# A change to a kernel

A Trainium2 kernel in Tile. Each change is traced through the code before it is run; then its result is given, and at the end why.

## The inputs

From the reference program:

~~~python
D_MODEL = 1024
BATCH = 1
SEQ = 512
DEPTH = 2
GRID_W = 64
CTX_LEN = 256
GLA_HEADS = 4
GLA_DK = 48
GLA_DV = 96
GLA_RANK = 16
GLA_TAU = 16.0
GLA_CHUNK = 64
SWA_HEADS = 6
SWA_KV_HEADS = 2
HEAD_DIM = 64
WINDOW = 128
Q_BLOCK = 128
ROPE_BASE = 10000.0
POOL_WINDOWS = (2, 4, 8, 16)
POOL_GROUP = 64
D_FF = 2816
CONV_W = 3
EPS = 1e-6
NEG_INF = -1e30
GLA_QK = GLA_HEADS * GLA_DK
GLA_V = GLA_HEADS * GLA_DV
SWA_Q = SWA_HEADS * HEAD_DIM
SWA_KV = SWA_KV_HEADS * HEAD_DIM
POOL_W = len(POOL_WINDOWS) * POOL_GROUP
MIX_W = GLA_V + SWA_Q + POOL_W
IN_SPLITS = (GLA_QK, GLA_QK, GLA_V, GLA_V, GLA_RANK, GLA_RANK, SWA_Q, SWA_KV, SWA_KV, POOL_W)
IN_W = GLA_QK * 2 + GLA_V * 2 + GLA_RANK * 2 + SWA_Q + SWA_KV * 2 + POOL_W
kernel_name = 'hybrid_gla_swa_pool_prefix_dit'
F32 = jnp.float32
_drawn_inputs = setup_inputs
def setup_inputs(seed: int = 0) -> dict:
    key = jax.random.key(seed)
    ks = jax.random.split(key, 24)
    D = D_MODEL
    nrm = lambda k, shape: jax.random.normal(k, shape, F32)
    return {
        'x': nrm(ks[0], (BATCH, SEQ, D)),
        'c': nrm(ks[1], (BATCH, D)),
        'ctx': nrm(ks[2], (BATCH, CTX_LEN, D)),
        'c_ctx': nrm(ks[3], (D,)),
        'w_ada': nrm(ks[4], (DEPTH, D, 6 * D)) * (0.5 * D ** -0.5),
        'b_ada': nrm(ks[5], (DEPTH, 6 * D)) * 0.02,
        'norm1_g': 1.0 + 0.02 * nrm(ks[6], (DEPTH, D)),
        'w_in': nrm(ks[7], (DEPTH, D, IN_W)) * D ** -0.5,
        'gla_w_dec': nrm(ks[8], (DEPTH, 2, GLA_RANK, GLA_QK)) * GLA_RANK ** -0.5,
        'gla_b_dec': nrm(ks[9], (DEPTH, 2, GLA_QK)) * 0.1,
        'gla_norm_g': 1.0 + 0.02 * nrm(ks[10], (DEPTH, GLA_DV)),
        'q_norm_g': 1.0 + 0.02 * nrm(ks[11], (DEPTH, HEAD_DIM)),
        'k_norm_g': 1.0 + 0.02 * nrm(ks[12], (DEPTH, HEAD_DIM)),
        'sink_logit': nrm(ks[13], (DEPTH, SWA_HEADS)),
        'pool_w': nrm(ks[14], (DEPTH, len(POOL_WINDOWS), POOL_GROUP, POOL_GROUP)) * POOL_GROUP ** -0.5,
        'pool_scale': 1.0 + 0.1 * nrm(ks[15], (DEPTH, POOL_W)),
        'w_out': nrm(ks[16], (DEPTH, MIX_W, D)) * MIX_W ** -0.5,
        'norm2_g': 1.0 + 0.02 * nrm(ks[17], (DEPTH, D)),
        'w_up': nrm(ks[18], (DEPTH, D, 2 * D_FF)) * D ** -0.5,
        'conv_w': nrm(ks[19], (DEPTH, CONV_W, 2 * D_FF)) * CONV_W ** -0.5,
        'conv_b': nrm(ks[20], (DEPTH, 2 * D_FF)) * 0.02,
        'w_down': nrm(ks[21], (DEPTH, D_FF, D)) * D_FF ** -0.5,
    }
def setup_inputs(seed=0):
    import zlib
    import numpy as np
    out = dict(_drawn_inputs(seed))
    spreads = {}
    factors = {'norm1_g': 7.06,
     'gla_b_dec': 7.427,
     'gla_norm_g': 8.0,
     'q_norm_g': 8.0,
     'k_norm_g': 8.0,
     'sink_logit': 8.0,
     'pool_scale': 2.859,
     'norm2_g': 6.532,
     'conv_b': 6.944}
    for name, (base, spread) in spreads.items():
        noise = np.random.default_rng([zlib.crc32(name.encode()), seed]).standard_normal(out[name].shape)
        drawn = base * np.exp(spread * noise) if base else spread * noise
        out[name] = __import__('jax').numpy.asarray(drawn.astype(out[name].dtype))
    for name, factor in factors.items():
        out[name] = (out[name] * factor).astype(out[name].dtype)
    return out
~~~

## The kernel

This version passes the check below. Parts that the changes do not touch are left out, as marked.

~~~python
from contextlib import ExitStack
import concourse.bass as bass
import concourse.tile as tile
from concourse import mybir
from concourse._compat import with_exitstack
F32 = mybir.dt.float32
F32R = mybir.dt.float32r
BF16 = mybir.dt.bfloat16
I32 = mybir.dt.int32
U8 = mybir.dt.uint8
AF = mybir.ActivationFunctionType
ALU = mybir.AluOpType
AX = mybir.AxisListType
D = 1024
KD = 8
# ... lines 16 to 21 left out
HG = 4
DK = 48
DV = 96
GQ, GK, GV, GG, ZF, AQ, AV, PU = 0, 192, 384, 768, 1152, 1184, 1696, 1824
# ... lines 26 to 32 stand in the diff
CTX = slice(513, 769)
def tok(t):
    b = 128 * t if t < 4 else 513 + 128 * (t - 4)
    return slice(b, b + 128)
# ... lines 37 to 40 left out
def trunk_kernel(ctx: ExitStack, tc: tile.TileContext, a, out, dbg=None):
    nc = tc.nc
    V, A, G, T = nc.vector, nc.scalar, nc.gpsimd, nc.tensor
    const = ctx.enter_context(tc.tile_pool(name="const", bufs=1))
    slabs = ctx.enter_context(tc.tile_pool(name="slabs", bufs=NSLAB))
    tiny = ctx.enter_context(tc.tile_pool(name="tiny", bufs=6))
    psum = ctx.enter_context(tc.tile_pool(name="psum", bufs=1, space=bass.MemoryType.PSUM))
    dram = ctx.enter_context(tc.tile_pool(name="dr", bufs=1, space=bass.MemoryType.DRAM))
    def slab(dt=F32, w=SW, name="sl"):
        return slabs.tile([128, w], dt, tag="s", name=name)
    class Ring:
        def __init__(self, pool, n, w, dt, name):
            self.t = [pool.tile([128, w], dt, name=f"{name}{i}") for i in range(n)]
            self.i = -1
# ... lines 55 to 61 stand in the diff
    tk2 = Ring(const, 2, 384, F32, "tk2")
    tdg = Ring(const, 2, 128, F32, "tdg")
    bb = Ring(psum, 2, 1024, F32, "bb")
    scp = psum.tile([128, 1024], F32, name="scp")
    msc = [psum.tile([128, 512], F32, name=f"msc{i}") for i in range(2)]
    bb3 = [bb.t[0], bb.t[1], scp]
# ... lines 68 to 72 left out
        if dbg is not None and name in dbg:
            nc.sync.dma_start(out=dbg[name], in_=ap)
    ident = const.tile([128, 128], F32, name="ident")
    nc.sync.dma_start(out=ident, in_=a["k_ident"])
    ones = const.tile([128, 128], F32, name="ones")
    V.memset(ones, 1.0)
    identb = const.tile([128, 128], BF16, name="identb")
    V.tensor_copy(identb, ident)
    bandb = const.tile([128, 2, 128], BF16, name="bandb")
    band32 = tkr()[:, 0:256]
    G.dma_start(out=band32, in_=a["k_band"])
    V.tensor_copy(bandb.rearrange("p a b -> p (a b)"), band32)
    tri = const.tile([128, 1024], U8, name="tri")
    tri32 = tkr()
    G.dma_start(out=tri32, in_=a["k_tri"])
    for i in range(2):
        V.tensor_copy(tri[:, 512 * i:512 * i + 512], tri32)
    scanm = const.tile([128, 512], F32, name="scanm")
    G.dma_start(out=scanm, in_=a["k_scan"])
    rope_c = const.tile([128, 4, 64], F32, name="rope_c")
    G.dma_start(out=rope_c, in_=a["k_cos"].rearrange("(t p) d -> p t d", p=128))
    rope_s = const.tile([128, 4, 64], F32, name="rope_s")
    G.dma_start(out=rope_s, in_=a["k_sin"].rearrange("(t p) d -> p t d", p=128))
    zbuf = [const.tile([128, 1024], F32, name=f"zbuf{i}") for i in range(1)]
# ... lines 97 to 109 left out
    xdram = dram.tile([KD, 128, XW], F32, name="xdram")
# ... lines 111 to 115 left out
        V.tensor_scalar(t.bitcast(I32), v.bitcast(I32), 1, None, op0=ALU.logical_shift_right)
        V.tensor_scalar(y.bitcast(I32), t.bitcast(I32), -1, 0x5F3759DF, op0=ALU.mult, op1=ALU.add)
        V.tensor_scalar(h, v, -0.5, None, op0=ALU.mult)
        for _ in range(3):
# ... lines 120 to 125 left out
        V.tensor_scalar(v, ss, inv_n, EPS, op0=ALU.mult, op1=ALU.add)
        return newton(v)
    nosync = mybir.DependencyInfo(mybir.DependencyClass.NoSync, mybir.DependencyReason.DATA)
    def after(inst, prev):
        def raw(x):
            return getattr(x, "ins", x)
        tc.add_manual_dep(raw(inst), raw(prev).name, nosync, reason="buffer order")
        return inst
    def transpose(out_ap, in_ap):
        T.transpose(out_ap, in_ap, ident)
    steps = []
    def step(fn, job=None):
        steps.append((job, fn))
# ... lines 139 to 154 left out
    def split(src, n=1024):
        hi, lo = whi(), wlo()
# ... lines 157 to 159 left out
    def wjob(*parts, n=1024):
        def load():
            st = wst()
            for view, src in parts:
                nc.sync.dma_start(out=view(st), in_=src)
            return split(st, n)
        return load
# ... lines 167 to 173 left out
    def kview(nk, n):
        return lambda st: st[:, 0:nk * n].rearrange("p (k n) -> p k n", k=nk)
    def rows(w, r0, nk, c0, n):
        return w[r0:r0 + 128 * nk, c0:c0 + n].rearrange("(k p) n -> p k n", p=128)
    def pairjob(w, half, c0, c1):
        if c1 == c0 + 128:
            return wjob((kview(4, 256), rows(w, 512 * half, 4, c0, 256)))
        return wjob(
            (lambda st: kview(4, 256)(st)[:, :, 0:128], rows(w, 512 * half, 4, c0, 128)),
            (lambda st: kview(4, 256)(st)[:, :, 128:256], rows(w, 512 * half, 4, c1, 128)),
        )
# ... lines 185 to 188 left out
    LATG = (slice(0, 512), LAT)
# ... lines 190 to 192 left out
    def ada_prep():
# ... lines 194 to 199 left out
        pt = msc[0][:, 0:128]
# ... lines 201 to 204 left out
    def ada_steps(l, q0, q1, ps):
        res = []
        bank = ps
        ps = ps[:, 0:256]
        def mk(kt):
            def fn(st):
                busy.add(id(bank)) if kt < KD - 1 else busy.discard(id(bank))
                for i in range(4):
                    T.matmul(ps[32 * i:32 * i + 32, :], cT[:, kt, :], st[:, 256 * i:256 * i + 256],
                             start=kt == 0, stop=kt == KD - 1, tile_position=(0, 32 * i))
                if kt == KD - 1:
                    sb = tkr()[:, 0:256]
                    V.tensor_copy(sb, ps)
                    for b in range(2):
                        transpose(ps[:, 128 * b:128 * b + 128], sb[:, 128 * b:128 * b + 128])
                    pv = ps.rearrange("p (b i s) -> p s i b", b=2, i=4)
                    for h, q in enumerate((q0, q1)):
                        for s in range(2):
                            V.tensor_tensor(modT[l][:, s, q:q + 4].rearrange("p (i b) -> p i b", b=2),
                                            pv[:, s, 2 * h:2 * h + 2],
                                            vecT[l][:, q:q + 4].rearrange("p (i b) -> p i b", b=2), op=ALU.add)
                        v, k0 = q // 8, q % 8
                        if v in (1, 4):
                            n = v // 3
                            g = vecT[l][:, 48 + 8 * n + k0:52 + 8 * n + k0]
                            for s in range(2):
                                V.scalar_tensor_tensor(amod[l][:, s, n, k0:k0 + 4], in0=modT[l][:, s, q:q + 4],
                                                       scalar=1.0, in1=g, op0=ALU.add, op1=ALU.mult)
            return fn
        for kt in range(KD):
            w = a["w_ada"][l, 128 * kt:128 * kt + 128]
            if q1 == q0 + 4:
                job = rawjob((lambda st: st, w[:, 128 * q0:128 * q0 + 1024]))
            else:
                job = rawjob((lambda st: st[:, 0:512], w[:, 128 * q0:128 * q0 + 512]),
                             (lambda st: st[:, 512:1024], w[:, 128 * q1:128 * q1 + 512]))
            res.append((job, mk(kt)))
        return res
    filler, filler1 = [], []
    def tick(n=1, f=filler):
        for _ in range(n):
            if f:
                job, fn = f.pop(0)
                step(fn, job)
    def load_vectors(l):
        st, s2 = tkr(), tkr()
        G.dma_start(out=st[0:NV, 0:128], in_=a["k_vecs"][l])
        G.dma_start(out=s2[0:66, 0:128], in_=a["k_cw"][l, 0:66])
        G.dma_start(out=s2[0:66, 128:256], in_=a["k_cw"][l, 66:132])
        pt = msc[1]
# ... lines 255 to 261 left out
        G.dma_start(out=wd, in_=a["k_wd"][l])
        G.dma_start(out=pw, in_=a["k_pw"][l])
        G.dma_start(out=gqk, in_=a["k_gqk"][l:l + 1, :].partition_broadcast(128))
        G.dma_start(out=sink, in_=a["sink_logit"][l:l + 1, :].partition_broadcast(128))
        V.tensor_scalar(nsink, sink, -1.0, None, op0=ALU.mult)
    def make_h(l, n, xs, rs, table, with_ctx=True):
# ... lines 268 to 276 left out
        for k in range(KD):
            t = slab(name="ht")
            hi = slab(F32R, name="hhi")
            lo = slab(F32R, name="hlo")
# ... lines 281 to 296 left out
    def acc_stats(acc, nt):
        pt = msc[1]
# ... lines 299 to 314 left out
    def load_x():
# ... lines 316 to 319 left out
        for t in range(6):
# ... lines 321 to 323 left out
            pt = bb3[t % 3]
# ... lines 325 to 330 left out
            V.tensor_tensor(ss[:, t:t + 1], h[:, 0:1], h[:, 1:2], op=ALU.add)
            for k in range(KD):
                (V.tensor_copy if k % 4 else A.copy)(xs[k][:, tok(t)], pt[:, 128 * k:128 * k + 128])
        st0["ss"] = ss
        st0["xs"] = xs
    def layer(l):
# ... lines 337 to 341 left out
        w_in = a["w_in"][l]
        def norm1():
# ... lines 344 to 346 left out
            for k in range(KD):
                G.dma_start(out=xdram[k], in_=st0["xs"][k][:, 0:XW])
            st0["xs"] = None
        step(norm1)
        def tm_chunk(key, ci, widths):
            def fn(hi, lo):
                ps = s[key] = bb3
                hh, hl = s["h"]
                order = [(k, t) for k in range(2) for t in toks] if ci < 3 else [(k, t) for t in toks for k in range(2)]
                for k, t in order:
# ... lines 357 to 360 left out
                    T.matmul(o, hh[kk][:, tok(t)], hi[:, 512 * k + c0:512 * k + c1], start=st, stop=False)
                    T.matmul(o, hh[kk][:, tok(t)], lo[:, 512 * k + c0:512 * k + c1], start=False, stop=False)
                    T.matmul(o, hl[kk][:, tok(t)], hi[:, 512 * k + c0:512 * k + c1], start=False, stop=sp)
            return fn
# ... lines 365 to 371 stand in the diff
            if last:
                V.memset(ssq[:, 32:48], 1.0)
            for t in toks:
                c0 = 0 if (full or t < 4) else 384
                pv = s["g1"][t // 2][:, 512 * (t % 2) + c0:512 * (t % 2) + 512]
                raw = slab(name="raw")
                A.copy(raw[:, c0:512], pv)
                sq = slab(name="qsq")
                A.activation(sq[:, c0:512], pv, func=AF.Square)
                V.tensor_reduce(ssq[:, 8 * t + c0 // 64:8 * t + 8],
                                sq[:, c0:512].rearrange("p (h d) -> p h d", d=64), axis=AX.X, op=ALU.add)
# ... lines 383 to 385 left out
            s["KT"] = [slab(F32R, name="KT") for _ in range(4)]
        step(prep_a)
        def prep_b(t):
            def fn():
                h0 = 0 if (full or t < 4) else 6
                raw = s["raw"].pop(t)
# ... lines 392 to 395 left out
                V.tensor_tensor(r3, r3, rsb, op=ALU.mult)
                G.tensor_tensor(raw[:, c0:512], raw[:, c0:512], gqk[:, c0:512], op=ALU.mult)
                y = raw
                if t < 4:
# ... lines 400 to 402 left out
                    G.tensor_tensor(m[:, 0:512].rearrange("p (h d) -> p h d", d=64), r3, sb, op=ALU.mult)
                    V.tensor_tensor(r3, r3, cb, op=ALU.mult)
                    m4 = m[:, 0:512].rearrange("p (b f i) -> p b f i", f=2, i=16)
                    r4 = raw[:, 0:512].rearrange("p (b f i) -> p b f i", f=2, i=16)
                    V.tensor_tensor(r4, r4, m4[:, :, ::-1, :], op=ALU.add)
                if h0 == 0:
# ... lines 409 to 411 left out
                    A.copy(q4[:, :, 0, :], yq)
                    V.tensor_tensor(q4[:, :, 1, :], yq, q4[:, :, 0, :].bitcast(F32), op=ALU.subtract)
                    QT = slab(F32R, name="QT")
                    for h0, nq in ((0, 4), (4, 2)):
                        pt = msc[0]
                        for h in range(nq):
                            transpose(pt[:, 128 * h:128 * h + 128],
                                      qs[:, 128 * (h0 + h):128 * (h0 + h) + 128].bitcast(F32))
                        A.copy(QT[:, 128 * h0:128 * (h0 + nq)], pt[:, 0:128 * nq])
# ... lines 421 to 424 left out
                for f in range(2):
                    A.copy(k4[:, :, f, :], yk)
                for f in range(2):
                    V.tensor_tensor(k4[:, :, 2 + f, :], yk, k4[:, :, f, :].bitcast(F32), op=ALU.subtract)
                pt = msc[0]
                for i in range(4):
                    transpose(pt[:, 128 * i:128 * i + 128], ks[:, 128 * i:128 * i + 128].bitcast(F32))
                for i in range(4):
                    (A.copy if i % 2 else V.tensor_copy)(s["KT"][i][:, 128 * t:128 * t + 128],
                                                         pt[:, 128 * i:128 * i + 128])
            return fn
        for ci in range(4):
# ... lines 437 to 452 stand in the diff
            if i not in s["mix"]:
                s["mix"][i] = slab(name="mix")
            return s["mix"][i]
        def att_loc(t):
            return list(range(max(0, t - 1), min(3, t + 1) + 1)) if t < 4 else []
        def att_score(t, j, g):
            def fn():
# ... lines 460 to 471 left out
                if loc:
                    o = scp[:, base:512]
                    r = slice(128 * loc[0], 128 * loc[0] + wl)
                    T.matmul(o, q, k0[:, r], start=True, stop=False)
                    nm = [(0, 0)] * (loc[0] < t) + [(len(loc) - 1, 1)] * (loc[-1] > t)
                    T.matmul(o, q, k1[:, r], start=False, stop=not nm)
                    for i, (b, side) in enumerate(nm):
                        T.matmul(scp[:, base + 128 * b:base + 128 * b + 128], identb, bandb[:, side, :],
                                 start=False, stop=i == len(nm) - 1)
                o = scp[:, 512:768]
                T.matmul(o, q, k0[:, 512:768], start=True, stop=False)
                T.matmul(o, q, k1[:, 512:768], start=False, stop=True)
                mx = tiny.tile([128, 1], F32, tag="mx", name="mx")
                V.tensor_reduce(mx, scp[:, base:768], axis=AX.X, op=ALU.max)
                V.tensor_scalar(negm[:, g:g + 1], mx, -0.125, nsink[:, h:h + 1], op0=ALU.mult, op1=ALU.min)
                p = slab(name="P")
                A.activation(p[:, 0:wl + 256], scp[:, base:768], func=AF.Exp, bias=negm[:, g:g + 1], scale=0.125,
                             accum_out=ls[:, g:g + 1])
                st["P"].append(p)
            return fn
        def att_value(t, j):
            def fn():
                st = s.pop(("att", t, j))
# ... lines 495 to 498 left out
                V.tensor_tensor(es, negm, sink[:, j:6:3], op=ALU.add)
                A.activation(es, es, func=AF.Exp)
                V.tensor_tensor(ls, ls, es, op=ALU.add)
# ... lines 502 to 504 left out
                for g in range(2):
                    V.tensor_scalar(P[g][:, 0:w], P[g][:, 0:w], rl[:, g:g + 1], None, op0=ALU.mult)
                    p = slab(name="PT")
                    for b0 in range(0, len(keys), 4):
                        pt = msc[0] if id(msc[1]) in busy else msc[g]
                        nb = min(4, len(keys) - b0)
                        for i in range(nb):
                            transpose(pt[:, 128 * i:128 * i + 128], P[g][:, 128 * (b0 + i):128 * (b0 + i) + 128])
                        (A.copy if g == 0 else V.tensor_copy)(p[:, 128 * b0:128 * (b0 + nb)], pt[:, 0:128 * nb])
                    PT.append(p)
# ... lines 515 to 521 stand in the diff
                    s["QT"].pop(t)
            return fn
        def fm_chunk(key, half, gr, done, ring=bb):
            def fn(hi, lo):
                if half == 0:
                    s[key] = [ring() for _ in range(2)]
                hh, hl = s["h"]
                order = [(k, m) for k in range(4) for m in range(2)] if half == 0 else \
                    [(k, m) for m in range(2) for k in range(4)]
                for k, m in order:
                    kk = 4 * half + k
                    c = 256 * k + 128 * m
                    acc3(s[key][m], hi[:, c:c + 128], lo[:, c:c + 128], hh[kk], hl[kk], gr,
                         kk == 0, kk == KD - 1)
                    if kk == KD - 1:
                        done(m, s[key][m])
            return fn
        both = (LATG, CTXPG)
        qg = both if full else (LATG,)
        kqw = XW
        qw = XW if full else 512
        def kq_job(half, c0, zcol):
            def load():
                st = wst()
                v = st[:, 0:896].rearrange("p (k n) -> p k n", k=4)
                nc.sync.dma_start(out=v[:, :, 0:192], in_=rows(w_in, 512 * half, 4, c0, 192))
                if zcol is not None:
                    nc.sync.dma_start(out=v[:, :, 192:224], in_=rows(w_in, 512 * half, 4, zcol, 32))
                hi, lo = whi(), wlo()
# ... lines 551 to 553 left out
                ih = A.copy(blk(hi, 0, 4, 0, 48), src)
                il = V.tensor_tensor(blk(lo, 0, 4, 0, 48), src, blk(hi, 0, 4, 0, 48).bitcast(F32), op=ALU.subtract)
                for x, i in ((hi, ih), (lo, il)):
                    after(G.memset(blk(x, 2 if zcol is not None else 0, 4, 48, 64).bitcast(F32), 0.0), i)
# ... lines 558 to 570 left out
        back = []
        for half in range(2):
            back.append((kq_job(half, GK, ZF), fm_chunk("kk", half, both, keep("k", kqw))))
        for half in range(2):
            back.append((kq_job(half, GQ, None), fm_chunk("qq", half, qg, keep("q", qw))))
        s["sg"] = {}
        def gate(i):
            def fn(m, ps):
                e = slab(name="sge")
                t = slab(name="sg")
                A.activation(e[:, 0:qw], ps[:, 0:qw], func=AF.Exp, scale=-1.0)
                G.tensor_scalar(e[:, 0:qw], e[:, 0:qw], 1.0, None, op0=ALU.add)
                V.reciprocal(e[:, 0:qw], e[:, 0:qw])
                V.scalar_tensor_tensor(t[:, 0:qw], in0=ps[:, 0:qw], scalar=vecT[l][:, 114 + i[m]:115 + i[m]],
                                       in1=e[:, 0:qw], op0=ALU.mult, op1=ALU.mult)
                s["sg"][i[m]] = t
            return fn
        s["pu"] = {}
        def keep_pu(i, ps):
            t = slab(name="pu")
            nseg = ((0, 8), (520, 528), (784, 792)) if full else ((0, 8), (520, 528))
            ic = A.copy(t[:, 8:520], ps[:, 0:512])
            for b0, b1 in nseg:
                after(G.memset(t[:, b0:b1], 0.0), ic)
            if full:
                A.copy(t[:, 528:784], ps[:, 513:769])
            s["pu"][i] = t
            s["pu_i"] = ic
        def pool_branch(i):
            def fn():
                n = 792 if full else 528
                u = s["pu"][i]
                inv = slab(name="inv")
                after(G.dma_start(out=inv[:, 0:n], in_=a["k_inv"][i][:, 0:n]), s["pu_i"])
                cur = u
                lv = 1
                tiles = {}
                lo_, hi_ = 0, n
                w_top, w_bot = (2, 4) if i == 0 else (8, 16)
                x2 = slab(name="x2")
                G.tensor_tensor(x2[:, 1:n], u[:, 0:n - 1], u[:, 1:n], op=ALU.add)
                if i == 0:
                    x4 = slab(name="x4")
                    G.tensor_tensor(x4[64:128, 2:n - 1], x2[64:128, 1:n - 2], x2[64:128, 3:n], op=ALU.add)
                    top, bot = x2, x4
                else:
                    x4 = slab(name="x4")
                    G.tensor_tensor(x4[:, 2:n - 1], x2[:, 1:n - 2], x2[:, 3:n], op=ALU.add)
                    x8 = slab(name="x8")
                    G.tensor_tensor(x8[:, 4:n - 3], x4[:, 2:n - 5], x4[:, 6:n - 1], op=ALU.add)
                    x16 = slab(name="x16")
                    G.tensor_tensor(x16[64:128, 8:n - 7], x8[64:128, 4:n - 11], x8[64:128, 12:n - 3], op=ALU.add)
                    top, bot = x8, x16
                m = slab(name="pm")
                r = slice(8, n - 8)
# ... lines 626 to 632 stand in the diff
                    T.matmul(ps[:, 512:768], pw[:, i, :], m[:, 528:784], start=True, stop=True)
                    rr.append((slice(512, 768), CTX))
                mx_ = mix_tile(6 + i)
                sc = vecT[l][:, 108 + i:109 + i]
                for p, x in rr:
# ... lines 638 to 661 stand in the diff
            if i < len(pairs):
# ... lines 663 to 683 stand in the diff
                t2 = slab(name="la2")
                A.activation(t1[:, 0:XW], z[:, 0:XW], func=AF.Abs, bias=bcol)
                A.activation(t1[:, 0:XW], t1[:, 0:XW], func=AF.Exp, scale=-1.0)
                A.activation(t1[:, 0:XW], t1[:, 0:XW], func=AF.Ln, bias=1.0)
                V.tensor_scalar(t2[:, 0:XW], z[:, 0:XW], bcol, 0.0, op0=ALU.add, op1=ALU.min)
                G.tensor_tensor(t2[:, 0:XW], t2[:, 0:XW], t1[:, 0:XW], op=ALU.subtract)
                B = t1
                for x, n in ((LAT, 512), (CTX, 256)):
                    if d == 0:
                        V.tensor_tensor_scan(B[:, x], scanm[:, 0:n], t2[:, x], 0.0, op0=ALU.mult, op1=ALU.add)
                    else:
                        V.tensor_tensor_scan(B[:, x][:, ::-1], scanm[:, 0:n], t2[:, x][:, ::-1], 0.0,
                                             op0=ALU.mult, op1=ALU.add)
                s["B"][d, pr] = B
            return fn
        s["dk"] = {}
        s["KE"] = {}
        s["ke"] = {}
        def kend(d, pr):
            def fn():
                B = s["B"][d, pr]
                e0 = 63 if d == 0 else 0
                dk = tiny.tile([128, 12], F32, tag=f"dk{d}{pr}", name="dk", bufs=1)
                A.activation(dk[:, 0:8], B[:, e0:512:64], func=AF.Exp, scale=1.0 / 16)
                A.activation(dk[:, 8:12], B[:, 513 + e0:769:64], func=AF.Exp, scale=1.0 / 16)
                s["dk"][d, pr] = dk
                t = slab(name="ke")
                for x, n in ((LAT, 8), (CTX, 4)):
                    b3 = B[:, x].rearrange("p (c i) -> p c i", i=64)
                    V.tensor_tensor(t[:, x].rearrange("p (c i) -> p c i", i=64),
                                    b3[:, :, e0:e0 + 1].to_broadcast([128, n, 64]), b3, op=ALU.subtract)
                    A.activation(t[:, x], t[:, x], func=AF.Exp, scale=1.0 / 16)
# ... lines 716 to 731 stand in the diff
            def fn():
                n = 4 if part == 0 else 8
                off = 8 if part == 0 else 0
                if part == 0 and i == 0:
                    for d in range(2):
# ... lines 737 to 744 stand in the diff
                    t, r = c // 2, c % 2
# ... lines 746 to 754 stand in the diff
                            if part == 0 and j < n:
                                cc = j if d == 0 else n - 1 - j
                                return s["SC"][d][:, 384 * pr + 96 * cc:384 * pr + 96 * cc + 96]
                            j = 0 if part == 0 else j
                            cc = j if d == 0 else 7 - j
                            return s["SL"][d, pr][:, 96 * cc:96 * cc + 96]
                        if part == 0 and i == 0:
                            V.tensor_copy(slot(1), upd)
                        else:
                            V.scalar_tensor_tensor(slot(i + 1), in0=slot(i), scalar=s["dk"][d, pr][:, c:c + 1],
                                                   in1=upd, op0=ALU.mult, op1=ALU.add)
            return fn
        s["qd"], s["ki"] = {}, {}
        def qdec(d, pr):
            def fn():
                B = s["B"].pop((d, pr))
                ki = slab(name="ki")
                qd = slab(name="qd")
                regs = (LAT, CTX) if full else (LAT,)
                for x in regs:
                    A.activation(ki[:, x], B[:, x], func=AF.Exp, scale=-1.0 / 16)
                    G.tensor_tensor(ki[:, x], ki[:, x], s["k"][pr][:, x], op=ALU.mult)
                    A.activation(qd[:, x], B[:, x], func=AF.Exp, scale=1.0 / 16)
                    iq = V.scalar_tensor_tensor(qd[:, x], in0=s["q"][pr][:, x], scalar=DK ** -0.5, in1=qd[:, x],
                                           op0=ALU.mult, op1=ALU.mult)
                s["qd"][d, pr] = qd
                s["ki"][d, pr] = ki
                s["qd_i"] = iq
            return fn
        def gla_score(t):
            def fn():
                for par in range(2):
                    for d in range(2):
                        for pr in range(2):
                            c = 512 * par + 256 * d + 128 * pr
                            T.matmul(scp[:, c:c + 128], s["ki"][d, pr][64 * par:64 * par + 64, tok(t)],
                                     s["qd"][d, pr][64 * par:64 * par + 64, tok(t)], start=True, stop=True)
                z = zbuf[0]
                V.copy_predicated(z, tri, scp)
                sm = tkr()
                z3 = z.rearrange("p (a d n) -> p a d n", a=2, d=2)
                V.tensor_tensor(sm.rearrange("p (a n) -> p a n", a=2), z3[:, :, 0, :], z3[:, :, 1, :], op=ALU.add)
                s["sm", t] = sm
            return fn
        def gla_out(t):
            def fn():
                sm = s.pop(("sm", t))
                raw, sq = tk2(), tk2()
                ss = tiny.tile([128, 4], F32, tag="gss", name="gss")
                for par in range(2):
                    o = msc[par]
                    for pr in range(2):
# ... lines 807 to 813 stand in the diff
                            for d in range(2):
                                if t < 4:
                                    S_ = s["SL"][d, pr][:, 96 * c:96 * c + 96]
                                else:
# ... lines 818 to 821 left out
                                todo.append((r, d, c, S_))
                        for i, (r, d, c, S_) in enumerate(todo):
                            T.matmul(o[64 * r:64 * r + 64, oc:oc + 96],
# ... lines 825 to 832 left out
                V.tensor_reduce(ss, sq.rearrange("p (h v) -> p h v", v=96), axis=AX.X, op=ALU.add)
                rs = rstd(ss, 1.0 / DV)
                r3 = raw.rearrange("p (h v) -> p h v", v=96)
                V.tensor_tensor(r3, r3, rs.unsqueeze(2).to_broadcast([128, 4, 96]), op=ALU.mult)
                pt = msc[0]
                for i in range(3):
                    transpose(pt[:, 128 * i:128 * i + 128], raw[:, 128 * i:128 * i + 128])
                for i in range(3):
# ... lines 841 to 852 stand in the diff
                gu.append(gla_score(gt[i]))
            if i > 0:
                gu.append(gla_out(gt[i - 1]))
        w_out = a["w_out"][l]
        def outjob(part, c0):
            if part == 0:
                return wjob(
                    (lambda st: kview(4, 256)(st)[0:64, 0:3, :],
                     w_out[384:576, c0:c0 + 256].rearrange("(k p) n -> p k n", p=64)),
                    (lambda st: kview(4, 256)(st)[64:128, 0:3, :],
                     w_out[576:768, c0:c0 + 256].rearrange("(k p) n -> p k n", p=64)),
                    (lambda st: kview(4, 256)(st)[:, 3, :], w_out[768:896, c0:c0 + 256]),
                )
            return wjob((lambda st: kview(4, 256)(st)[:, 0, :], w_out[896:1024, c0:c0 + 256]),
                        (lambda st: kview(4, 256)(st)[:, 1:4, :], rows(w_out, 0, 3, c0, 256)))
        kmap = ((3, 4, 5, 6), (7, 0, 1, 2))
        og = (LATG, CTXG) if full else (LATG,)
        regs = [(0, slice(0, 512), LAT)] + ([(1, slice(512, 768), CTX)] if full else [])
        xregs = [LAT, CTX] if full else [LAT]
        def reload():
            xs = []
# ... lines 874 to 880 stand in the diff
        def residual(m, ps, gi):
            x = s["xs"][m]
            for g, p, r in regs:
                V.scalar_tensor_tensor(x[:, r], in0=ps[:, p], scalar=modT[l][:, g, 8 * gi + m:8 * gi + m + 1],
                                       in1=x[:, r], op0=ALU.mult, op1=ALU.add)
        def mix_split(kk):
            w = XW if full else 512
            f = s["mix"].pop(kk)
            hi, lo = slab(F32R, name="mixh"), slab(F32R, name="mixl")
            for x in xregs:
                A.copy(hi[:, x], f[:, x])
                V.tensor_tensor(lo[:, x], f[:, x], hi[:, x].bitcast(F32), op=ALU.subtract)
            s["mixh"][kk], s["mixl"][kk] = hi, lo
        s["mixh"], s["mixl"] = {}, {}
        def out_chunk(mp, part):
            def fn(hi, lo):
                if mp == 0:
                    for kk in kmap[part]:
                        mix_split(kk)
                pss = [bb() for _ in range(2)]
                for m in range(2):
                    for i, kk in enumerate(kmap[part]):
                        c = 256 * i + 128 * m
                        acc3(pss[m], hi[:, c:c + 128], lo[:, c:c + 128], s["mixh"][kk], s["mixl"][kk], og,
                             i == 0, i == 3)
                    residual(2 * mp + m, pss[m], 2)
# ... lines 907 to 918 stand in the diff
            rs = rstd(ss, 1.0 / D)
            s["mixh"] = s["mixl"] = None
            s["h"] = make_h(l, 1, s["xs"], rs, "silu_and_others", with_ctx=full)
            s["act"] = {}
# ... lines 923 to 925 left out
        step(norm2)
# ... lines 927 to 929 left out
        def conv(m_tile, ps):
# ... lines 931 to 935 left out
            if full:
                for (p, x), w in zip(((slice(0, W - 1), slice(1, W)), (slice(1, W), slice(0, W - 1))), (w0, w2)):
                    V.scalar_tensor_tensor(t[:, x], in0=ps[:, p], scalar=w, in1=t[:, x], op0=ALU.mult, op1=ALU.add)
            else:
                for (p, x), w in zip(rr, (w0, w2)):
                    V.scalar_tensor_tensor(t[:, x], in0=ps[:, p], scalar=w, in1=t[:, x], op0=ALU.mult, op1=ALU.add)
            return t
        def up_done(j):
            def fn(m, ps):
# ... lines 945 to 947 left out
                ta, tg = s.pop("ta"), conv(KF + j, ps)
                A.activation(tg[:, 0:W], tg[:, 0:W], func=AF.Silu)
                G.tensor_tensor(ta[:, 0:W], ta[:, 0:W], tg[:, 0:W], op=ALU.mult)
                hi = slab(F32R, name="ahi")
                lo = slab(F32R, name="alo")
                A.copy(hi[:, 0:W], ta[:, 0:W])
                V.tensor_tensor(lo[:, 0:W], ta[:, 0:W], hi[:, 0:W].bitcast(F32), op=ALU.subtract)
# ... lines 955 to 978 left out
        def out_rows(m):
            x = s["xs"][m]
            pt = msc[m % 2]
# ... lines 982 to 987 left out
        def down(j0, nk, final):
            for mp in range(4):
                step(down_chunk(j0, nk, mp, final), wjob((kview(nk, 256), rows(w_down, 128 * j0, nk, 256 * mp, 256)), n=256 * nk))
                tick(1, filler1)
# ... lines 992 to 994 left out
        for gi, nk in enumerate(FF_GROUPS):
# ... lines 996 to 999 left out
            if gi == len(FF_GROUPS) - 1:
# ... lines 1001 to 1004 left out
                step(alloc_acc)
            down(j0, nk, gi == len(FF_GROUPS) - 1)
            j0 += nk
        if not last:
            def next_stats():
                for k in range(KD):
                    G.memset(s["xs"][k][:, 512:770:257], 0.0)
# ... lines 1012 to 1016 left out
            step(next_stats)
    step(ada_prep)
    step(lambda: load_vectors(0))
    step(load_x)
    for hf in range(2):
# ... lines 1022 to 1029 stand in the diff
        layer(l)
    run_steps()
_INS = ["x", "c", "ctx", "c_ctx", "w_ada", "w_in", "sink_logit", "w_out", "w_up", "w_down"]
def _layout(inputs):
# ... lines 1034 to 1064 left out
    same = (i[:, None] // 64) == (i[None, :] // 64)
# ... lines 1066 to 1074 left out
    inv = np.power(f(10000.0), -np.arange(nf, dtype=f) / f(nf)).astype(f)
# ... lines 1076 to 1101 left out
~~~

## The check

Each version is built for the chip and then run in the instruction-level simulator with its race detector on. The run must end, and the outputs must be finite and agree with the reference within bounds. A version can fail by a data race, a semaphore race, a deadlock, NaN or inf, wrong values, a read of memory that it has not written, or a refusal by the build. The simulator fills memory that was never written with NaN and refuses most reads of bytes that still belong to an earlier tile. Tile gives a tile its slot at its first write; tiles of one tag take their slots in the order in which the code first writes them, while other ready work may be reordered; a deadlock over slots is found when the kernel is built.

## Change 1, to the kernel above

~~~diff
--- before.py
+++ after.py
@@ -26,7 +26,8 @@
 NV = 117
 XW = 770
 SW = 792
-NSLAB = 43
+NSLAB = 42
+ATT_SHARE = 0.5
 FF_GROUPS = (4, 4, 4, 4, 4, 2)
 LAT = slice(0, 512)
 CTXP = slice(512, 770)
@@ -55,7 +56,7 @@
         def __call__(self):
             self.i = (self.i + 1) % len(self.t)
             return self.t[self.i]
-    wst = Ring(const, 3, 1024, F32, "wst")
+    wst = Ring(const, 4, 1024, F32, "wst")
     whi = Ring(const, 3, 1024, F32R, "whi")
     wlo = Ring(const, 3, 1024, F32R, "wlo")
     tkr = Ring(const, 2, 512, F32, "tk")
@@ -365,7 +366,7 @@
         for ci in range(4):
             job = wjob((kview(2, 512), rows(w_in, 256 * ci, 2, AQ, 512)))
             step(tm_chunk("g1", ci, lambda t: (0, 512) if (full or t < 4) else (384, 512)), job)
-            tick(3)
+            tick(1)
         def prep_a():
             s["raw"] = {}
             ssq = tiny.tile([128, 48], F32, tag="ssq", name="ssq")
@@ -437,16 +438,21 @@
             job = wjob((lambda st: kview(2, 512)(st)[:, :, 0:128], rows(w_in, 256 * ci, 2, AV, 128)),
                        (lambda st: kview(2, 512)(st)[:, :, 128:512], rows(w_in, 256 * ci, 2, GV, 384)))
             step(tm_chunk("g2", ci, lambda t: (0, 512)), job)
-            tick(3)
+            tick(1)
             if ci == 0:
                 for t in range(6):
                     step(prep_b(t))
         def evac_v():
-            s["V"] = []
+            s["av"] = slab(name="av")
+            s["gv"] = [slab(name="gv") for _ in range(3)]
             for t in range(6):
-                v = slab(name="v")
-                (A.copy if t % 2 else V.tensor_copy)(v[:, 0:512], s["g2"][t // 2][:, 512 * (t % 2):512 * (t % 2) + 512])
-                s["V"].append(v)
+                p = s["g2"][t // 2][:, 512 * (t % 2):512 * (t % 2) + 512]
+                e0, e1 = (A.copy, V.tensor_copy) if t % 2 else (V.tensor_copy, A.copy)
+                e0(s["av"][:, 128 * t:128 * t + 128], p[:, 0:128])
+                e1(s["gv"][t // 2][:, 384 * (t % 2):384 * (t % 2) + 384], p[:, 128:512])
+        def gv(t, h):
+            c = 384 * (t % 2) + 96 * h
+            return s["gv"][t // 2][:, c:c + 96]
         step(evac_v)
         s["mix"] = {}
         def mix_tile(i):
@@ -515,7 +521,7 @@
                 o = msc[0][:, 0:128]
                 for i, kt_ in enumerate(keys):
                     for g in range(2):
-                        T.matmul(o[64 * g:64 * g + 64, :], s["V"][kt_][:, 64 * g:64 * g + 64],
+                        T.matmul(o[64 * g:64 * g + 64, :], s["av"][:, 128 * kt_ + 64 * g:128 * kt_ + 64 * g + 64],
                                  PT[g][:, 128 * i:128 * i + 128], start=i == 0, stop=i == len(keys) - 1)
                 A.copy(mix_tile(3 + j)[:, tok(t)], o)
                 if j == 2:
@@ -626,7 +632,7 @@
                 G.tensor_tensor(m[0:64, r], top[0:64, r], inv[0:64, r], op=ALU.mult)
                 G.tensor_tensor(m[64:128, r], bot[64:128, r], inv[64:128, r], op=ALU.mult)
                 G.tensor_tensor(m[:, r], m[:, r], u[:, r], op=ALU.subtract)
-                ps = scp
+                ps = bb()
                 T.matmul(ps[:, 0:512], pw[:, i, :], m[:, 8:520], start=True, stop=True)
                 rr = [(slice(0, 512), LAT)]
                 if full:
@@ -638,24 +644,22 @@
                     A.activation(mx_[:, x], ps[:, p], func=AF.Copy, scale=sc)
                 s["pu"].pop(i)
             return fn
-        def last_pair(m, ps):
-            if m == 0:
-                gate([2, 2])(0, ps)
-            else:
-                keep_pu(0, ps)
+        def keep_pu2(m, ps):
+            keep_pu(m, ps)
+        for half in range(2):
+            back.append((pairjob(w_in, half, PU, PU + 128), fm_chunk("f2", half, qg, keep_pu2)))
+        n_pool = len(back)
         for half in range(2):
             back.append((pairjob(w_in, half, GG, GG + 128), fm_chunk("f1", half, qg, gate([0, 1]))))
-        for half in range(2):
-            back.append((pairjob(w_in, half, GG + 256, PU), fm_chunk("f2", half, qg, last_pair)))
-        def pu1(hi, lo):
+        def gg2(hi, lo):
             ps = bb()
             hh, hl = s["h"]
             for k in range(KD):
                 acc3(ps, hi[:, 128 * k:128 * k + 128], lo[:, 128 * k:128 * k + 128], hh[k], hl[k], qg,
                      k == 0, k == KD - 1)
-            keep_pu(1, ps)
+            gate([2])(0, ps)
             s["h"] = None
-        back.append((wjob((kview(8, 128), rows(w_in, 0, 8, PU + 128, 128))), pu1))
+        back.append((wjob((kview(8, 128), rows(w_in, 0, 8, GG + 256, 128))), gg2))
         pairs = [(t, j) for t in ((4, 5, 0, 1, 2, 3) if full else range(4)) for j in range(3)]
         units = []
         for i in range(len(pairs) + 1):
@@ -663,21 +667,24 @@
                 units += [att_score(*pairs[i], g) for g in range(2)]
             if i > 0:
                 units.append(att_value(*pairs[i - 1]))
+        s["units"] = units
         done_u = 0
         for i, (job, fn) in enumerate(back):
-            upto = (i + 1) * len(units) // len(back)
+            upto = (i + 1) * int(len(units) * ATT_SHARE) // len(back)
             for u in units[done_u:upto]:
                 step(u)
             done_u = upto
             step(fn, job)
             tick(2)
-        for i in range(2):
-            step(pool_branch(i))
+            if i + 1 == n_pool:
+                for i2 in range(2):
+                    step(pool_branch(i2))
+        units = units[done_u:]
         s["B"] = {}
         def decay(d, pr):
             def fn():
                 bcol = vecT[l][:, 110 + 2 * d + pr:111 + 2 * d + pr]
-                z = scp
+                z = bb()
                 for o, m in both:
                     T.matmul(z[:, o], wd[:, 2 * d + pr, :], s["k"][0][:, m], start=True, stop=True)
                 t1 = slab(name="la1")
@@ -716,16 +723,15 @@
                     G.tensor_tensor(t[:, x], t[:, x], s["k"][pr][:, x], op=ALU.mult)
                 s["ke"][d, pr] = t
             return fn
-        def kend_T(t):
+        def kend_T(d, pr):
             def fn():
-                pt = msc[t % 2]
-                for i, (d, pr) in enumerate(((0, 0), (0, 1), (1, 0), (1, 1))):
-                    transpose(pt[:, 128 * i:128 * i + 128], s["ke"][d, pr][:, tok(t)])
+                pt = bb()
+                ke = s["ke"].pop((d, pr))
+                for t in range(6):
+                    transpose(pt[:, 128 * t:128 * t + 128], ke[:, tok(t)])
                 e = slab(name="KE")
-                A.copy(e[:, 0:512], pt)
-                s["KE"][t] = e
-                if len(s["KE"]) == 6:
-                    s["ke"] = None
+                A.copy(e[:, 0:768], pt[:, 0:768])
+                s["KE"][d, pr] = e
             return fn
         s["SL"], s["SC"] = {}, {}
         def state(part, i):
@@ -737,8 +743,9 @@
                         s["SC"][d] = slab(name="SC")
                         for pr in range(2):
                             s["SL"][d, pr] = slab(name="SL")
+                bk = bb()
                 for d in range(2):
-                    ps = msc[d]
+                    ps = bk[:, 512 * d:512 * d + 512]
                     c = off + (i if d == 0 else n - 1 - i)
                     if part == 1 and i == n - 1:
                         continue
@@ -746,9 +753,8 @@
                     for pr in range(2):
                         for hh in range(2):
                             T.matmul(ps[64 * hh:64 * hh + 64, 96 * pr:96 * pr + 96],
-                                     s["KE"][t][64 * r:64 * r + 64, 256 * d + 128 * pr + 64 * hh:256 * d + 128 * pr + 64 * hh + 64],
-                                     s["V"][t][64 * r:64 * r + 64, 128 + 96 * (2 * pr + hh):128 + 96 * (2 * pr + hh) + 96],
-                                     start=True, stop=True)
+                                     s["KE"][d, pr][64 * r:64 * r + 64, 128 * t + 64 * hh:128 * t + 64 * hh + 64],
+                                     gv(t, 2 * pr + hh)[64 * r:64 * r + 64, :], start=True, stop=True)
                     for pr in range(2):
                         upd = ps[:, 96 * pr:96 * pr + 96]
                         def slot(j):
@@ -807,7 +813,7 @@
                         h = 2 * pr + par
                         oc = 96 * pr
                         T.matmul(o[:, oc:oc + 96], sm[:, 256 * par + 128 * pr:256 * par + 128 * pr + 128],
-                                 s["V"][t][:, 128 + 96 * h:128 + 96 * h + 96], start=True, stop=False)
+                                 gv(t, h), start=True, stop=False)
                         todo = []
                         for r in range(2):
                             c = 2 * t + r
@@ -841,12 +847,18 @@
                     V.tensor_tensor(mix_tile(i)[:, tok(t)], pt[:, 128 * i:128 * i + 128], s["sg"][i][:, tok(t)],
                                     op=ALU.mult)
             return fn
-        gu = [decay(d, pr) for d in range(2) for pr in range(2)]
-        gu += [kend(d, pr) for d in range(2) for pr in range(2)]
-        gu += [kend_T(t) for t in range(6)]
-        gu += [qdec(d, pr) for d in range(2) for pr in range(2)]
-        gu += [state(0, i) for i in range(4)]
-        gu += [state(1, i) for i in range(7)]
+        g1u = []
+        for d in range(2):
+            for pr in range(2):
+                g1u += [decay(d, pr), kend(d, pr), kend_T(d, pr)]
+        g1u += [state(0, i) for i in range(4)]
+        g1u += [state(1, i) for i in range(7)]
+        for i in range(max(len(g1u), len(units))):
+            for lst in (units, g1u):
+                n0, n1 = i * len(lst) // max(len(g1u), len(units)), (i + 1) * len(lst) // max(len(g1u), len(units))
+                for u in lst[n0:n1]:
+                    step(u)
+        gu = [qdec(d, pr) for d in range(2) for pr in range(2)]
         gt = (4, 5, 0, 1, 2, 3) if full else (0, 1, 2, 3)
         for i in range(len(gt) + 1):
             if i < len(gt):
@@ -874,7 +886,7 @@
             w = XW if full else 512
             for k in range(KD):
                 x = slab(name=f"x{k}")
-                after(G.dma_start(out=x[:, 0:w], in_=xdram[k][:, 0:w]), s["qd_i"])
+                G.dma_start(out=x[:, 0:w], in_=xdram[k][:, 0:w])
                 xs.append(x)
             s["xs"] = xs
             s["acc"] = slab(name="acc")
@@ -907,12 +919,19 @@
                     if part == 1:
                         square_acc(s["acc"], s["xs"][2 * mp + m], mp == 0 and m == 0, xregs)
             return fn
-        for u in gu:
+        for u in gu[:4]:
             step(u)
         step(reload)
-        for part in range(2):
-            for mp in range(4):
-                step(out_chunk(mp, part), outjob(part, 256 * mp))
+        gu = gu[4:]
+        done_u = 0
+        for mp in range(4):
+            upto = (mp + 1) * len(gu) // 4
+            for u in gu[done_u:upto]:
+                step(u)
+            done_u = upto
+            step(out_chunk(mp, 0), outjob(0, 256 * mp))
+        for mp in range(4):
+            step(out_chunk(mp, 1), outjob(1, 256 * mp))
         def norm2():
             nt = 6 if full else 4
             ss = acc_stats(s["acc"], nt)
@@ -1022,8 +1041,9 @@
         for job, fn in ada_steps(0, 4 * hf, 8 + 4 * hf, msc[0]):
             step(fn, job)
     step(lambda: load_vectors(1))
-    for v in (2, 3, 4, 5):
+    for v in (2, 3, 4):
         filler.extend(ada_steps(0, 8 * v, 8 * v + 4, msc[1]))
+    filler1.extend(ada_steps(0, 40, 44, msc[1]))
     for v in range(6):
         filler1.extend(ada_steps(1, 8 * v, 8 * v + 4, msc[v % 2]))
     for l in range(DEPTH):
~~~

### Trace

1. Hunks, in order.
 - `NSLAB` 43→42; `ATT_SHARE = 0.5`.
 - `wst` ring 3→4 (SBUF).
 - g1 and g2 loops: `tick(3)`→`tick(1)`.
 - `evac_v`: six `v` slabs become one `av` and three `gv`; helper `gv(t, h)`.
 - `att_value`: reads `av`.
 - `pool_branch`: PSUM `scp`→`bb()`.
 - `back` reordered: kk, qq, PU pair (`f2`), GG pair (`f1`), `gg2`; `n_pool`.
 - Units paced by `ATT_SHARE`; pool branches moved inside the back loop.
 - `decay`, `state` and `kend_T` use `bb()`; `KE` keyed by (d, pr).
 - `gla_out` uses `gv`.
 - GLA units interleaved with the remaining attention.
 - `reload` loses its `after`; it moves ahead of the GLA outputs.
 - Last ada filler (40, 44) moves to `filler1`.

2. Space. The slab pool loses 3168 B and `wst` gains 4096 B, net +928 B per partition. The printed const tiles and the slabs come to about 193,200 B against roughly 212,900 B. The unprinted consts (`wd`, `pw`, `gqk`, vectors) cannot be totalled, but growth is small.

3. `av`/`gv` indices. `av` has 6×128 = 768 columns, within 792. `gv[t//2]` column 384·(t%2)+96h ends at 768 for t=5, h=3. The sources are `p[:, 0:128]` and `p[:, 128:512]`, the same split as the old `128 + 96*h`. All writes come in `evac_v`, ahead of every read.

4. `KE`. The old slice was `256*d+128*pr+64*hh` of tile t; the new one is `128*t + 64*hh` of tile (d, pr). `kend_T` writes 768 columns from six transposes: t=0..3 in the first bank, t=4,5 in the second. `state` uses `bk[:, 0:512]` and `bk[:, 512:1024]`, one bank per d. Values match.

5. `gg2`: weights GG+256, eight k-blocks of 128, then `gate([2])(0, ps)`, so `i[m]` is 2. `keep_pu2(m, ps)` receives m=0,1 and fills `pu[0]`, `pu[1]` and `pu_i` before the pool branches read them. `n_pool` is 6, so the pool runs after i=5.

6. Does layer 0 have its modulation in time? Ticks before `reload` number 4+4+18 = 26; filler holds 24, vectors 2, 3, 4. Vector 5 sits at the head of `filler1`, whose first printed tick is in `down`. The final residual's place is left out, so nothing is concluded against it.

7. `reload` without `after`: the DMA reads `xdram`, written by G DMAs in `norm1`. Tile tracks both accesses and generates the semaphore. The removed edge was NoSync and governed order only.

8. Slabs: does moving the pool branches ahead of the last use of h exhaust 42 slots? Formerly they ran after `s["h"] = None`; now `gg2`, which reads every `hh[k]` and `hl[k]`, comes later. Calibration on the old code: at unit 26 (value 7) the live set is h 16, KT 4, QT 3, V 6, k 2, q 2, mix 3, P 4, PT 2 = 42 of 43. It fits, so the counting method agrees with a passing build.

9. New pacing, full layer: 18 pairs, 54 units, `int(54*0.5)` = 27 over nine jobs, three per job. Through i=5 that is 18 units: scores of pairs 0..5, values of 0..4, and the first score of pair 6. Pair 5 is (5, 2); pair 6 is (0, 0).

10. Live slabs as `pool_branch(0)` begins:
 - h: 16 (eight `hhi`, eight `hlo`), read later by f1 and `gg2`;
 - KT: 4; QT: t=0..3, 4 (t=4 and 5 have had their last score);
 - `av` and `gv`: 4; k: 2; q: 2;
 - mix 3, 4, 5: 3; `pu`: 2;
 - P: two of pair 5, one of pair 6: 3.
 The sum is 40.

11. The branch then writes `inv`, `x2`, `x4` and `pm`. `m` is formed from `top` (x2), `bot` (x4) and `inv`, so all four coexist: 44 against 42. Slots 41 and 42 go to `inv` and `x2`; `x4` finds none.

12. Can later work free a slot first? Slabs are first written in code order, so no later slab can get a slot before `x4`, but slab-free instructions may run ahead.
 - h: f1 matmuls write `bb` tiles that the two pool branches write earlier, so they wait. `gg2` comes later still.
 - P of pair 5: the scaling is in place and the transposes go to PSUM, so P[0] can be released. P[1] goes to `msc[0] if id(msc[1]) in busy else msc[g]`. Ticks so far are 4+4+12 = 20, and 20 mod 8 = 4 leaves an ada accumulation open, so `busy` holds msc[1]. Both g use msc[0]; P[1] must wait for P[0]'s copy into PT, which is a later slab. One slot is gained, not two.
 - KT, QT[0..3], k, q, V, mix: their final readers come after later P, B or mix slabs.
 The best case is 39 + 4 = 43, still one over; then `pm` is stuck while x2, x4 and inv wait for it.

13. `pool_branch(1)` would be similar: `inv`, `x8`, `x16`, `pm` together, plus mix 6 already taken while `pu[0]` is released.

14. Remaining places. After `reload`: x 8, SL 4, SC 2, qd and ki 8, gv 3, sg 3, mix up to 8 = 36. Four mix splits add one net each, and the last peaks at 41. It just fits. Reordering `out_chunk(mp, 0)` among GLA outputs is sound, because kmap part 0 needs only mix 3..6, done earlier.

15. Weighing. Indices, names and PSUM use close. The pool branches now hold four temporaries while all sixteen h slabs live, needing 43 to 44 of 42 slots, with release dependent on later slabs. That is a cycle over slots found at build. The margin is narrow and the `keep` and `att_score` lines are partly unseen, so some doubt remains. The forecast is a deadlock.

Verdict before the run: it deadlocks (chance of passing: 27 in 100).

### Result

The version deadlocked.

~~~text
DeadlockException: Deadlock detected!
Tile pm_1790 (needed by I-1791, InstTensorTensor from kernel.py::632) is waiting for a slot of tag 's' of pool 'slabs' (bufs=42); all of that tag's slots are held by KT_777, KT_778, KT_779, KT_780, P_1676, P_1709, QT_835, QT_866, QT_897, QT_928, av_1150, gv_1151, gv_1152, gv_1153, hhi_456, hhi_468, hhi_479, hhi_490, hhi_501, hhi_512, hhi_523, hhi_534, hlo_457, hlo_469, hlo_480, hlo_491, hlo_502, hlo_513, hlo_524, hlo_535, inv_1784, kq_1320, kq_1346, kq_1526, kq_1552, mix_1284, mix_1389, mix_1490, pu_1736, pu_1766, x2_1786, x4_1788.
If the tiles on a line above must be live at the same time, raise bufs= for their tag or give some of them another tag.
  line 1118, in kernel: with tile.TileContext(nc) as tc:
~~~

## Trying a fix

Steps 10 to 12 found this: `pm_1790` waits while `inv_1784`, `x2_1786` and `x4_1788` fill slots 40 to 42, beside 39 others. `m` can overwrite `inv` elementwise. `gate` spends a spare slab likewise beside all sixteen h slabs, so `t` takes over `e`.

~~~diff
--- before.py
+++ after.py
@@ -584,5 +584,5 @@
             def fn(m, ps):
                 e = slab(name="sge")
-                t = slab(name="sg")
+                t = e
                 A.activation(e[:, 0:qw], ps[:, 0:qw], func=AF.Exp, scale=-1.0)
                 G.tensor_scalar(e[:, 0:qw], e[:, 0:qw], 1.0, None, op0=ALU.add)
@@ -628,5 +628,5 @@
                     G.tensor_tensor(x16[64:128, 8:n - 7], x8[64:128, 4:n - 11], x8[64:128, 12:n - 3], op=ALU.add)
                     top, bot = x8, x16
-                m = slab(name="pm")
+                m = inv
                 r = slice(8, n - 8)
                 G.tensor_tensor(m[0:64, r], top[0:64, r], inv[0:64, r], op=ALU.mult)
~~~

The first branch then needs 39 + 3 = 42 slots, and the second frees x2 before x8 and x4 before x16. The f1 gates peak at 40 + 2 = 42. Both in-place products read and write the same elements, so values hold. The risk is zero margin there and a margin of one at the mix splits, 41, together with left-out slab users and the left-out `filler1` ticks that now serve 56 jobs. Chance of passing: 71 in 100.

The patched version passed the check.

The run bears out the slot cause: with `m = inv` and `t = e` together, the build and the check complete. The patched version was not run on a chip. It cures the fault and keeps the 42 slots and the early pool branches. `t = e` was not tested alone, so its need is not proven. It gives up separate tiles for factor and result. By the code, `x8` and `x16` could reuse the tiles of `x2` and `x4`.

## Why change 1 failed

The rule is Tile's: tiles of one tag are first written in code order, so work behind a waiting tile that needs a new slab of that tag cannot free a slot for it. A tile holds its slot from its first write to its last use. At the first write of `pm`, that instruction still reads `inv` and `x2`, and the next one reads `x4`, so all four need slots at once unless the result is written over a tile such as `inv`. Before the change the pool branches ran after the whole `back` loop, past the last reader of the h slabs, with 43 slots.

On a chip. The build stops while the instructions are being ordered, so no program exists and nothing reaches a chip.

The trace in hindsight. Steps 10 to 12 decided it, and the cause is the real one. Step 10's 40 counts three `P`; step 12 then credits one release, and its best case of 43 is borne out by the message.

Step 11 is false where it gives slots 41 and 42 to `inv` and `x2` and says "`x4` finds none": with one `P` released, `inv`, `x2` and `x4` fill slots 40 to 42, and `pm_1790` is the tile without one. Step 12 mends it.

The other counts recompute: 27 units, three per job, 18 before the branch, 20 ticks.

The result settles step 15's doubt about the narrow margin. Step 13's second branch was not reached in the failing version; in the patched version it builds. Steps 2 and 6 rested partly on left-out lines and concluded nothing against the change.

To carry over. When a unit with several slab temporaries is moved ahead of the last reader of a large live set, or the slot count is cut, list every tile live at that point, add the temporaries that must coexist, and credit only releases that need no later slab of the same tag.
